# Paired in-chunk lookup matmuls, delayed lookups for the late tiles, and a ScalarE index blend in the tail

A Trainium2 kernel in Tile, reviewed for correctness before it was run.

## The reference

~~~python
import numpy as np
def setup_inputs():
    return {
        "x": np.random.randn(8192, 8192).astype(np.float32),
    }
def reference(x: np.ndarray) -> np.ndarray:
    return np.argmax(x, axis=1)
import numpy as _np_drawn
_drawn = setup_inputs
def setup_inputs():
    _np_drawn.random.seed(203429487)
    return _drawn()
~~~

## The kernel before

This version passed the check below.

~~~python
from contextlib import ExitStack
import concourse.bass as bass
import concourse.tile as tile
from concourse import bass_utils, mybir
from concourse._compat import with_exitstack
F32 = mybir.dt.float32
U32 = mybir.dt.uint32
I32 = mybir.dt.int32
ALU = mybir.AluOpType
AX = mybir.AxisListType
BF16 = mybir.dt.bfloat16
U16 = mybir.dt.uint16
ACTF = mybir.ActivationFunctionType
@with_exitstack
def kernel_body(
    ctx: ExitStack,
    tc: tile.TileContext,
    x: bass.AP,
    out: bass.AP,
):
    nc = tc.nc
    keep = tc.keep_in_program_order
    N, M = x.shape
    P = 128
    C = 128
    L = M // C
    H = L // 2
    R = 16
    NT = N // P
    lpool = ctx.enter_context(tc.tile_pool(name="lead", bufs=1))
    gpool = ctx.enter_context(tc.tile_pool(name="gathered", bufs=2))
    xpool = ctx.enter_context(tc.tile_pool(name="x_sbuf", bufs=5))
    epool = ctx.enter_context(tc.tile_pool(name="matches", bufs=2))
    opool = ctx.enter_context(tc.tile_pool(name="stored", bufs=1))
    spool = ctx.enter_context(tc.tile_pool(name="small", bufs=3))
    ppool = ctx.enter_context(tc.tile_pool(name="psum", bufs=1, space=bass.MemoryType.PSUM))
    oth = out.tensor
    def out_view(shape):
        return type(oth)(name=oth.name, shape=shape, dtype=I32, base_partition=oth.base_partition).ap()
    out_rows = out_view([NT, 2 * P])
    out_pairs = out_view([N, 2])
    x_flat = x.tensor.reshape([N * C, L]).ap()
    def iota(t, pattern, base, mult):
        nc.gpsimd.iota(out=t, pattern=pattern, base=base, channel_multiplier=mult,
                       allow_small_or_imprecise_dtypes=True)
    def pool_scalar(out, in0, scalar, op):
        keep(nc.gpsimd.tensor_scalar(out=out, in0=in0, scalar1=scalar, scalar2=None, op0=op))
    halves = lpool.tile([P, 2], F32)
    iota(halves, [[H, 2]], 0, 0)
    pool_scalar(halves, halves, 1.0 / L, ALU.mult)
    base = lpool.tile([P, NT], F32)
    iota(base, [[P * C, NT]], 0, C)
    ident = lpool.tile([P, P], F32)
    iota(ident, [[1, P]], 0, -1)
    tri = lpool.tile([P, P], BF16)
    pool_scalar(tri, ident, 0.0, ALU.is_ge)
    pool_scalar(ident, ident, 0.0, ALU.is_equal)
    ident_l = lpool.tile([P, P], F32)
    pool_scalar(ident_l, ident, float(L), ALU.mult)
    ident_b = lpool.tile([P, P], BF16)
    pool_scalar(ident_b, ident, 1.0, ALU.mult)
    ones = lpool.tile([1, P], BF16)
    nc.gpsimd.memset(ones, 1.0)
    place = lpool.tile([1, C], BF16)
    iota(place, [[-1, C]], 0, 0)
    sel_flat = lpool.tile([P, R, P + 1], BF16)
    nc.gpsimd.memset(sel_flat, 0.0)
    pool_scalar(sel_flat[:, :, 0:P].rearrange("p r (a b) -> p r a b", b=R)[:, :, :, 0],
                ident.rearrange("p (a r) -> p r a", r=R), 1.0, ALU.mult)
    sel = sel_flat.rearrange("p r q -> p (r q)")[:, 0:R * P].rearrange("p (r m) -> p r m", m=P)
    k_all = lpool.tile([P, NT], F32)
    k2_all = lpool.tile([P, NT], F32)
    o_last = lpool.tile([P, 2], I32)
    nc.gpsimd.memset(o_last, 0)
    pad = lpool.tile([P, 240], F32)
    nc.gpsimd.memset(pad, 0)
    def load_reduce(t, cm, loads, widths):
        assert sum(widths) <= M and sum(loads) == M
        xt = xpool.tile([P, M], F32, tag="xt")
        at = 0
        for w in loads:
            keep(nc.sync.dma_start(out=xt[:, at:at + w], in_=x[t * P:(t + 1) * P, at:at + w]))
            at += w
        at = 0
        for w in widths:
            c0, c1 = at // L, (at + w) // L
            keep(nc.vector.reduce_max(
                out=cm[:, c0:c1], in_=xt[:, at:at + w].rearrange("p (c l) -> p c l", l=L), axis=AX.X))
            at += w
        return xt
    def first_zero(dst, turned_ps, n):
        turned = spool.tile([n, P], BF16, tag=f"turned{n}")
        keep(nc.scalar.copy(out=turned, in_=turned_ps))
        run = ppool.tile([P, n], F32, tag=f"run{n}")
        nc.tensor.matmul(run, lhsT=turned, rhs=tri[0:n, 0:n], start=True, stop=False)
        nc.tensor.matmul(run, lhsT=ones, rhs=place[:, 0:n], start=False, stop=True)
        before = spool.tile([P, n], BF16, tag=f"before{n}")
        keep(nc.scalar.activation(out=before, in_=run, func=ACTF.Relu, accum_out=dst))
    def differ(out, vals, mx):
        keep(nc.scalar.activation(out=out, in_=vals, func=ACTF.Sign, bias=mx, scale=-1.0))
    def find_chunk(t, cm, xt):
        mx = spool.tile([P, 1], F32, tag="mx")
        keep(nc.vector.reduce_max(out=mx, in_=cm, axis=AX.X))
        dc = spool.tile([P, C], BF16, tag="dc")
        differ(dc, cm, mx)
        turned_ps = ppool.tile([C, P], F32, tag="turned_c")
        nc.tensor.matmul(turned_ps, lhsT=dc, rhs=ident_b, start=True, stop=True)
        k = k_all[:, t:t + 1]
        first_zero(k, turned_ps, C)
        idx = spool.tile([P, 2], U16, tag="idx")
        keep(nc.gpsimd.tensor_scalar(out=idx, in0=halves, scalar1=k, scalar2=float(L),
                                     op0=ALU.add, op1=ALU.mult))
        ga = gpool.tile([P, 2 * R, H], F32, tag="ga")
        keep(nc.gpsimd.indirect_copy(ga, xt.rearrange("p (n h) -> p n h", h=H), idx, i_know_this_is_slow=True))
        return mx, ga
    def pick_own(mx, ga):
        de = epool.tile([P, R, 2, H], BF16, tag="de")
        differ(de.rearrange("p r h l -> p h r l"), ga.rearrange("p (h r) l -> p h r l", h=2), mx)
        turned_ps = ppool.tile([L, P], F32, tag="turned_l")
        for r in range(R):
            nc.tensor.matmul(turned_ps, lhsT=de[:, r, :, :].rearrange("p h l -> p (h l)"),
                             rhs=sel[:, r, :], start=r == 0, stop=r == R - 1)
        return turned_ps
    def store(t0, n):
        ps = ppool.tile([n, P], F32, tag="ps")
        nc.tensor.matmul(ps, lhsT=k_all[:, t0:t0 + n], rhs=ident_l, start=True, stop=False)
        nc.tensor.matmul(ps, lhsT=k2_all[:, t0:t0 + n], rhs=ident, start=False, stop=True)
        o = opool.tile([n, P, 2], I32, tag=f"o{t0}")
        nc.gpsimd.memset(o, 0)
        keep(nc.scalar.copy(out=o[:, :, 0:1], in_=ps.unsqueeze(2)))
        keep(nc.scalar.dma_start(out=out_rows[t0:t0 + n, :], in_=o.rearrange("t p two -> t (p two)")))
    waiting = []
    def find_place():
        if waiting:
            t, turned_ps = waiting.pop()
            first_zero(k2_all[:, t:t + 1], turned_ps, L)
    for t in range(63):
        cm = spool.tile([P, C], F32, tag="cm")
        if t < 54:
            loads = [M]
        elif t < 60:
            loads = [M // 2] * 2
        else:
            loads = [[4096, 2048, 2048], [3072, 3072, 2048], [3072, 2048, 2048, 1024]][t - 60]
        xt = load_reduce(t, cm, loads, loads)
        mx, ga = find_chunk(t, cm, xt)
        find_place()
        waiting.append((t, pick_own(mx, ga)))
        if t == 61:
            store(0, 60)
    Z = 1280
    A = M - Z
    cm63 = spool.tile([P, A // L], F32, tag="cm63")
    w = [2048] * 2 + [1024] * 2 + [768]
    xt = load_reduce(63, cm63, w + [Z], w)
    m8 = spool.tile([P, 8], F32, tag="m8")
    keep(nc.vector.max(out=m8, in_=cm63))
    c8 = spool.tile([P, 8], U32, tag="c8")
    keep(nc.vector.max_index(out=c8, in_max=m8, in_values=cm63))
    idx63 = spool.tile([P, 1], U32, tag="idx63")
    keep(nc.vector.tensor_tensor(out=idx63, in0=c8[:, 0:1], in1=base[:, 63:64], op=ALU.add))
    ga63 = spool.tile([P, L], F32, tag="ga63")
    keep(nc.gpsimd.indirect_dma_start(
        out=ga63, out_offset=None, in_=x_flat[:, :],
        in_offset=bass.IndirectOffsetOnAxis(ap=idx63[:, :1], axis=0)))
    at_c = spool.tile([P, 1], F32, tag="at_c")
    keep(nc.scalar.activation(out=at_c, in_=c8[:, 0:1], func=ACTF.Copy, scale=float(L)))
    find_place()
    store(60, 3)
    z8 = spool.tile([P, 8], F32, tag="z8")
    keep(nc.vector.max(out=z8, in_=xt[:, A:M]))
    zi = spool.tile([P, 8], U32, tag="zi")
    keep(nc.vector.max_index(out=zi, in_max=z8, in_values=xt[:, A:M]))
    first = spool.tile([P, 1], F32, tag="first")
    keep(nc.vector.tensor_tensor(out=first, in0=m8[:, 0:1], in1=z8[:, 0:1], op=ALU.is_ge))
    at_z = spool.tile([P, 1], F32, tag="at_z")
    keep(nc.vector.tensor_scalar(out=at_z, in0=zi[:, 0:1], scalar1=float(A), scalar2=None, op0=ALU.add))
    at = spool.tile([P, 1], F32, tag="at")
    keep(nc.vector.tensor_tensor(out=at, in0=at_c, in1=at_z, op=ALU.subtract))
    keep(nc.vector.scalar_tensor_tensor(out=at, in0=at, scalar=first, in1=at_z, op0=ALU.mult, op1=ALU.add))
    l8 = spool.tile([P, 8], U32, tag="l8")
    keep(nc.vector.max_index(out=l8, in_max=m8, in_values=ga63))
    keep(nc.vector.scalar_tensor_tensor(out=o_last[:, 0:1], in0=l8[:, 0:1], scalar=first, in1=at,
                                        op0=ALU.mult, op1=ALU.add))
    nc.sync.dma_start(out=out_pairs[63 * P:, :], in_=o_last)
_INS = ['x']
_OUTS = [((8192,), 'int64')]
def kernel(**inputs):
    import numpy as _np
    import concourse.bacc as _bacc
    import concourse.tile as _tile
    from concourse import mybir as _mybir
    from concourse.bass_utils import run_bass_kernel_spmd as _run
    nc = _bacc.Bacc("TRN2", target_bir_lowering=False, num_devices=1)
    arrays, args = {}, []
    for name in _INS:
        a = _np.ascontiguousarray(inputs[name])
        if a.dtype.kind in "iu":
            a = a.astype(_np.int64)
        arrays[f"in_{name}_dram"] = a
        args.append(nc.dram_tensor(f"in_{name}_dram", a.shape, _mybir.dt.from_np(a.dtype), kind="ExternalInput").ap())
    for i, (shape, dtype) in enumerate(_OUTS):
        dt = _mybir.dt.from_np(_np.dtype(dtype))
        args.append(nc.dram_tensor(f"out_{i}_dram", shape, dt, kind="ExternalOutput").ap())
    with _tile.TileContext(nc) as tc:
        kernel_body(tc, *args)
    r = _run(nc, [arrays], core_ids=[0])
    got = tuple(r.results[0][f"out_{i}_dram"] for i in range(len(_OUTS)))
    return got[0]
~~~

## The change

The change halves the TensorE work of picking each row's own gathered chunk. Two chunk slots go into one 128-column stationary operand, and a block-diagonal prefix sum with a parity-dependent offset keeps only the row's own half. Near the end of the run, each tile's lookup is issued after the first reduction of the next tile, so VectorE is not held up behind it. In the last tile, the choice between the two column ranges moves to ScalarE, and the last grouped store goes out on the sync queue.

~~~diff
--- before.py
+++ after.py
@@ -62,20 +62,36 @@
     ones = lpool.tile([1, P], BF16)
     nc.gpsimd.memset(ones, 1.0)
     place = lpool.tile([1, C], BF16)
     iota(place, [[-1, C]], 0, 0)
-    sel_flat = lpool.tile([P, R, P + 1], BF16)
-    nc.gpsimd.memset(sel_flat, 0.0)
-    pool_scalar(sel_flat[:, :, 0:P].rearrange("p r (a b) -> p r a b", b=R)[:, :, :, 0],
-                ident.rearrange("p (a r) -> p r a", r=R), 1.0, ALU.mult)
-    sel = sel_flat.rearrange("p r q -> p (r q)")[:, 0:R * P].rearrange("p (r m) -> p r m", m=P)
+    tri_two = lpool.tile([P, 2, L], BF16)
+    nc.gpsimd.memset(tri_two, 0.0)
+    for j in range(2):
+        pool_scalar(tri_two[j * L:(j + 1) * L, j, :], tri[j * L:(j + 1) * L, j * L:(j + 1) * L], 1.0, ALU.mult)
+    place_two = lpool.tile([2, 2, L], F32)
+    iota(place_two, [[1, 2], [0, L]], 0, -1)
+    keep(nc.gpsimd.tensor_tensor(out=place_two, in0=place_two, in1=place_two, op=ALU.mult))
+    pool_scalar(place_two, place_two, -2.0 * L, ALU.mult)
+    place_l = lpool.tile([2, 2, L], F32)
+    iota(place_l, [[0, 2], [-1, L]], 0, 0)
+    place_b = lpool.tile([2, 2, L], BF16)
+    keep(nc.gpsimd.tensor_tensor(out=place_b, in0=place_two, in1=place_l, op=ALU.add))
+    parity_f = lpool.tile([2, P // 2, 2], F32)
+    iota(parity_f, [[0, P // 2], [1, 2]], 0, -1)
+    parity = lpool.tile([2, P], BF16)
+    pool_scalar(parity.rearrange("j (a b) -> j a b", b=2), parity_f, 0.0, ALU.is_equal)
+    sel = lpool.tile([P, R // 2, P], BF16)
+    nc.gpsimd.memset(sel, 0.0)
+    for r in range(R // 2):
+        pool_scalar(sel[:, r, :].rearrange("p (a b) -> p a b", b=R)[:, :, 2 * r:2 * r + 2],
+                    ident.rearrange("p (a b) -> p a b", b=R)[:, :, 2 * r:2 * r + 2], 1.0, ALU.mult)
     k_all = lpool.tile([P, NT], F32)
     k2_all = lpool.tile([P, NT], F32)
     o_last = lpool.tile([P, 2], I32)
     nc.gpsimd.memset(o_last, 0)
-    pad = lpool.tile([P, 240], F32)
+    pad = lpool.tile([P, 184], F32)
     nc.gpsimd.memset(pad, 0)
-    def load_reduce(t, cm, loads, widths):
+    def load_reduce(t, cm, loads, widths, after_first=lambda: None):
         assert sum(widths) <= M and sum(loads) == M
         xt = xpool.tile([P, M], F32, tag="xt")
         at = 0
         for w in loads:
@@ -85,17 +101,19 @@
         for w in widths:
             c0, c1 = at // L, (at + w) // L
             keep(nc.vector.reduce_max(
                 out=cm[:, c0:c1], in_=xt[:, at:at + w].rearrange("p (c l) -> p c l", l=L), axis=AX.X))
+            if at == 0:
+                after_first()
             at += w
         return xt
-    def first_zero(dst, turned_ps, n):
-        turned = spool.tile([n, P], BF16, tag=f"turned{n}")
+    def first_zero(dst, turned_ps, sums, places, of):
+        turned = spool.tile([P, P], BF16, tag="turned")
         keep(nc.scalar.copy(out=turned, in_=turned_ps))
-        run = ppool.tile([P, n], F32, tag=f"run{n}")
-        nc.tensor.matmul(run, lhsT=turned, rhs=tri[0:n, 0:n], start=True, stop=False)
-        nc.tensor.matmul(run, lhsT=ones, rhs=place[:, 0:n], start=False, stop=True)
-        before = spool.tile([P, n], BF16, tag=f"before{n}")
+        run = ppool.tile([P, P], F32, tag="run")
+        nc.tensor.matmul(run, lhsT=turned, rhs=sums, start=True, stop=False)
+        nc.tensor.matmul(run, lhsT=of, rhs=places, start=False, stop=True)
+        before = spool.tile([P, P], BF16, tag="before")
         keep(nc.scalar.activation(out=before, in_=run, func=ACTF.Relu, accum_out=dst))
     def differ(out, vals, mx):
         keep(nc.scalar.activation(out=out, in_=vals, func=ACTF.Sign, bias=mx, scale=-1.0))
     def find_chunk(t, cm, xt):
@@ -105,9 +123,9 @@
         differ(dc, cm, mx)
         turned_ps = ppool.tile([C, P], F32, tag="turned_c")
         nc.tensor.matmul(turned_ps, lhsT=dc, rhs=ident_b, start=True, stop=True)
         k = k_all[:, t:t + 1]
-        first_zero(k, turned_ps, C)
+        first_zero(k, turned_ps, tri, place, ones)
         idx = spool.tile([P, 2], U16, tag="idx")
         keep(nc.gpsimd.tensor_scalar(out=idx, in0=halves, scalar1=k, scalar2=float(L),
                                      op0=ALU.add, op1=ALU.mult))
         ga = gpool.tile([P, 2 * R, H], F32, tag="ga")
@@ -115,44 +133,50 @@
         return mx, ga
     def pick_own(mx, ga):
         de = epool.tile([P, R, 2, H], BF16, tag="de")
         differ(de.rearrange("p r h l -> p h r l"), ga.rearrange("p (h r) l -> p h r l", h=2), mx)
-        turned_ps = ppool.tile([L, P], F32, tag="turned_l")
-        for r in range(R):
-            nc.tensor.matmul(turned_ps, lhsT=de[:, r, :, :].rearrange("p h l -> p (h l)"),
-                             rhs=sel[:, r, :], start=r == 0, stop=r == R - 1)
+        turned_ps = ppool.tile([2 * L, P], F32, tag="turned_l")
+        for r in range(R // 2):
+            nc.tensor.matmul(turned_ps, lhsT=de[:, 2 * r:2 * r + 2, :, :].rearrange("p r h l -> p (r h l)"),
+                             rhs=sel[:, r, :], start=r == 0, stop=r == R // 2 - 1)
         return turned_ps
     def store(t0, n):
         ps = ppool.tile([n, P], F32, tag="ps")
         nc.tensor.matmul(ps, lhsT=k_all[:, t0:t0 + n], rhs=ident_l, start=True, stop=False)
         nc.tensor.matmul(ps, lhsT=k2_all[:, t0:t0 + n], rhs=ident, start=False, stop=True)
         o = opool.tile([n, P, 2], I32, tag=f"o{t0}")
         nc.gpsimd.memset(o, 0)
         keep(nc.scalar.copy(out=o[:, :, 0:1], in_=ps.unsqueeze(2)))
-        keep(nc.scalar.dma_start(out=out_rows[t0:t0 + n, :], in_=o.rearrange("t p two -> t (p two)")))
+        keep((nc.sync if t0 else nc.scalar).dma_start(out=out_rows[t0:t0 + n, :], in_=o.rearrange("t p two -> t (p two)")))
     waiting = []
     def find_place():
         if waiting:
             t, turned_ps = waiting.pop()
-            first_zero(k2_all[:, t:t + 1], turned_ps, L)
+            first_zero(k2_all[:, t:t + 1], turned_ps, tri_two.rearrange("p j l -> p (j l)"),
+                       place_b.rearrange("i j l -> i (j l)"), parity)
+    def look_up(t, cm, xt):
+        mx, ga = find_chunk(t, cm, xt)
+        find_place()
+        waiting.append((t, pick_own(mx, ga)))
+    last = None
     for t in range(63):
         cm = spool.tile([P, C], F32, tag="cm")
         if t < 54:
             loads = [M]
-        elif t < 60:
+        elif t < 61:
             loads = [M // 2] * 2
         else:
-            loads = [[4096, 2048, 2048], [3072, 3072, 2048], [3072, 2048, 2048, 1024]][t - 60]
-        xt = load_reduce(t, cm, loads, loads)
-        mx, ga = find_chunk(t, cm, xt)
-        find_place()
-        waiting.append((t, pick_own(mx, ga)))
-        if t == 61:
+            loads = [[3072, 3072, 2048], [M // 4] * 4][t - 61]
+        xt = load_reduce(t, cm, loads, loads, (lambda: look_up(*last)) if t > 54 else lambda: None)
+        if t == 62:
             store(0, 60)
+        last = (t, cm, xt)
+        if t < 54 or t == 62:
+            look_up(*last)
     Z = 1280
     A = M - Z
     cm63 = spool.tile([P, A // L], F32, tag="cm63")
-    w = [2048] * 2 + [1024] * 2 + [768]
+    w = [2048] * 2 + [1024] * 2 + [512, 256]
     xt = load_reduce(63, cm63, w + [Z], w)
     m8 = spool.tile([P, 8], F32, tag="m8")
     keep(nc.vector.max(out=m8, in_=cm63))
     c8 = spool.tile([P, 8], U32, tag="c8")
@@ -162,23 +186,24 @@
     ga63 = spool.tile([P, L], F32, tag="ga63")
     keep(nc.gpsimd.indirect_dma_start(
         out=ga63, out_offset=None, in_=x_flat[:, :],
         in_offset=bass.IndirectOffsetOnAxis(ap=idx63[:, :1], axis=0)))
-    at_c = spool.tile([P, 1], F32, tag="at_c")
-    keep(nc.scalar.activation(out=at_c, in_=c8[:, 0:1], func=ACTF.Copy, scale=float(L)))
+    c_a = spool.tile([P, 1], F32, tag="c_a")
+    keep(nc.scalar.activation(out=c_a, in_=c8[:, 0:1], func=ACTF.Copy, scale=float(L), bias=-float(A)))
     find_place()
-    store(60, 3)
     z8 = spool.tile([P, 8], F32, tag="z8")
     keep(nc.vector.max(out=z8, in_=xt[:, A:M]))
+    first = spool.tile([P, 1], F32, tag="first")
+    keep(nc.vector.tensor_tensor(out=first, in0=m8[:, 0:1], in1=z8[:, 0:1], op=ALU.is_ge))
     zi = spool.tile([P, 8], U32, tag="zi")
     keep(nc.vector.max_index(out=zi, in_max=z8, in_values=xt[:, A:M]))
-    first = spool.tile([P, 1], F32, tag="first")
-    keep(nc.vector.tensor_tensor(out=first, in0=m8[:, 0:1], in1=z8[:, 0:1], op=ALU.is_ge))
-    at_z = spool.tile([P, 1], F32, tag="at_z")
-    keep(nc.vector.tensor_scalar(out=at_z, in0=zi[:, 0:1], scalar1=float(A), scalar2=None, op0=ALU.add))
+    other = spool.tile([P, 1], F32, tag="other")
+    keep(nc.scalar.activation(out=other, in_=first, func=ACTF.Copy, scale=-1.0, bias=1.0))
+    at_c = spool.tile([P, 1], F32, tag="at_c")
+    keep(nc.scalar.activation(out=at_c, in_=c_a, func=ACTF.Copy, scale=first, bias=float(A)))
+    store(60, 3)
     at = spool.tile([P, 1], F32, tag="at")
-    keep(nc.vector.tensor_tensor(out=at, in0=at_c, in1=at_z, op=ALU.subtract))
-    keep(nc.vector.scalar_tensor_tensor(out=at, in0=at, scalar=first, in1=at_z, op0=ALU.mult, op1=ALU.add))
+    keep(nc.scalar.activation(out=at, in_=zi[:, 0:1], func=ACTF.Identity, scale=other, bias=at_c))
     l8 = spool.tile([P, 8], U32, tag="l8")
     keep(nc.vector.max_index(out=l8, in_max=m8, in_values=ga63))
     keep(nc.vector.scalar_tensor_tensor(out=o_last[:, 0:1], in0=l8[:, 0:1], scalar=first, in1=at,
                                         op0=ALU.mult, op1=ALU.add))
~~~

## The check

The check is the build for the chip, then a run in the instruction-level simulator with its race detector on. The run must end, and the outputs must be finite and agree with the reference within bounds. The ways it can end:

A. it passes
B. a data race: two accesses to the same memory (SBUF, PSUM or DRAM) that nothing orders, a PSUM bank conflict among them
C. a semaphore race: a wait that different increments can meet, or an increment or clear that is not ordered with a wait and can change what the wait sees
D. deadlock or hang: instructions wait on each other for ever, whether the build finds the cycle, the simulator stops, or the run times out
E. NaN or inf turns up in an output or on the way
F. wrong values: finite, but they differ from the reference by more than the check allows
G. a read of memory that was never written or still holds another tile's data, or an access out of bounds
H. the build refuses the kernel: no space, an operand or instruction that the hardware rules do not allow, or a check of the builder such as low-precision accumulation
I. the chip stops the program with an error

## The review, before the run

**Paired pick.** `de[:, 2 * r:2 * r + 2, :, :]` is contiguous in `[P, R, 2, H]`, so `"p r h l -> p (r h l)"` is a valid 128-column `lhsT`. `sel[p, r, m]` is 1 where p = m and (m % 16)//2 = r. Summed over 8 matmuls, row (j, l) of `turned_ps` for column m holds `de[m, 2*((m%16)//2)+j, l]`. The row's own chunk is therefore the half j = m % 2.

**Prefix sum.** `tri_two` is zeroed, then gets two 64×64 triangles on matching partitions.
- `place_two` is (j−i)², then times −128, giving 0 or −128. Adding −l gives −191 at the lowest, and integers of that size are exact in bf16.
- `parity[i, p]` is 1 where p % 2 = i.
- Own half: count − l is 1 before the first zero and ≤ 0 from it on.
- Other half: at most (l+1) − 128 − l = −127, which Relu removes.
- The accumulated sum is the position in the chunk. The chunk search still uses `tri`, `place` and `ones` at n = 128.

**PSUM.** The tags are `turned_c`, `run`, `turned_l` and `ps`, which is four banks at `bufs=1`. `run` now serves both searches. In `look_up` the chunk search finishes with its Relu before `find_place` writes the next `run`. `find_place` also copies `turned_l` out before `pick_own` rewrites it. Each group begins with `start=True` in its own bank; with each reader ahead of the next write, there is no slot cycle.

**SBUF.** In the constant pool, 4128 + 960 bytes leave. 256 + 512 + 512 + 256 + 512 + 256 + 2048 + 736 = 5088 come in, so the total is unchanged. The whole is about 193 KB per partition, under the usable 208 KiB.

**Delayed lookups.**
- Tiles 0–53 are looked up at once. Tile 54 waits for tile 55, and so on; tile 61 runs inside 62, and 62 runs at the end of its own trip.
- The lambda reads `last` while it is still the previous tile, because `last = (t, cm, xt)` follows the load.
- `cm` has three slots and needs two. `xt` has five; tile 59's load waits for tile 54's gather, which needs only tile 55's first part.
- The load widths 3072+3072+2048 and 4×2048 each total 8192 and are multiples of 64.

**Stores.** At `store(0, 60)`, `look_up(61)` has already placed tile 60, so columns 0–59 of `k_all` and `k2_all` are all written. `look_up(62)` places 61, and the later `find_place()` places 62 before `store(60, 3)`. The sync DMA for rows 60–62 and the final one for row block 63 cover disjoint DRAM elements.

**Tail.** 2048·2 + 1024·2 + 512 + 256 = 6912 = A.
- `c_a` = 64c − A, and `at_c` = `c_a`·first + A. `other` = 1 − first, and `at` = zi·other + `at_c`.
- With first = 1, `at` is 64c, and l8 is added. With first = 0, `at` is zi + A, and l8 is multiplied by zero.
- `l8[:, 0]` is always found, because `ga63` is the chunk that holds `m8[:, 0]`. All values are exact in fp32.
- ScalarE now reads its own results as input, scale and bias; Tile tracks these like any other read. The kept orders on VectorE (z8, first, zi, l8) and ScalarE (c_a, other, at_c, store copy, at) form no cycle.

**Uninitialised data.** `tri_two` and `sel` are memset before their partial writes. The other new constants are fully written by iota or by an elementwise operation.

**Least trusted place.** `func=ACTF.Copy, scale=first, bias=float(A)` combines a per-partition scale with a nonzero immediate bias on Copy. The Trainium skill's "ScalarE: Activation LUTs" page says ACTIVATE computes func(scale·in + bias), with immediate or pointer operands. The code uses immediate biases with Copy and a pointer bias only with Identity and `Sign`. A builder restriction, or a Copy that ignores its bias, would be the way this fails.

Chances: A 87%, B 2%, C 1%, D 2%, E 1%, F 3%, G 1%, H 3%, I 0%.

Forecast: A.

## The result

The version passed the check. It also gave the right result on a Trainium2 chip.

## Why

The run passed, so the lines below explain a result that is known. No variant with a part left out is shown, so each slip named here is worked out from the code and was not run.

**Own half against neighbour's half.** The paired matmul puts two chunks into 128 rows of `turned_ps`, and only the row's own chunk may count. `sel` is 1 only where p = m and the slot pair is the one holding m % 16, so each column receives one `Sign` value per row. The own half is j = m % 2, which is what `parity` encodes. `tri_two` is block-diagonal, so the two halves are counted apart. With offset −l, the own half gives 1 before the first zero and at most 0 from there on.

In the other half `Sign` gives at most 1, whatever the other slot of the pair gathered. Its count is therefore at most l + 1, and with −128 − l added the total is at most −127. `Relu` removes it. Using `tri` for `sums` would have added the j = 0 count into the j = 1 half and spoiled odd rows. Swapped parity would have counted the place in the other slot of the pair. The offset itself has wide slack, because any clearly negative value serves.

**bf16 constants.** The own half needs 0 to −63 and the other half reaches −191. All are integers below 256 in size, hence exact in bf16.

**Zero fill.** `nc.gpsimd.memset(sel, 0.0)` and the memset of `tri_two` come before partial writes. Without them the matmuls would read bytes never written.

**Shared PSUM.** `run` has one slot and now serves both searches. The code order is chunk search, its `Relu`, then `find_place()`. Tiles of one tag are first written in that order, and Tile makes the second wait for the first one's reader. `turned_l` is copied out in `find_place()` before `pick_own` rewrites it. The four tags take four of eight banks, and each group opens with `start=True` in its own bank.

**Delayed lookups.** Trips 0–53 look up their own tile, trips 55–62 look up the tile before, and trip 62 also looks up its own. That is 54 + 8 + 1 = 63 lookups, one per tile, in order. `last` is reassigned only after `load_reduce` returns, so the lambda sees the previous tile. Two `cm` tiles are live against three slots. The load for tile 59 needs tile 54's slot. That slot is freed by a gather that waits for tile 55's first part, which is earlier on the sync queue, so no cycle closes.

**Stores.** At `store(0, 60)` in trip 62, `look_up(61)` has already placed tile 60. The same store after the load in trip 60 would have read column 59 of `k2_all` unwritten. `store(60, 3)` follows the `find_place()` that fills column 62.

**Tail blend.** With `first` = 1, `at_c` = (64c − A) + A = 64c and `other` = 0. With `first` = 0, `at_c` = A and `other` = 1, giving zi + A. If `Copy` ignored its immediate bias, `other` would be −1 for `first` = 1 and the index would come out as 64c − zi + l8. The passing values therefore show the bias took effect. The widths sum to 6912 = A, so `cm63` has its 108 columns filled.

The evidence does not settle how the kernel behaves on inputs with ties or NaN, nor whether `Copy` with a pointer bias would build. No run of either is shown.

## On a chip

A simulator pass leaves open whether the chip's ScalarE gives an exact 0 from `Sign` only at the maximum, and the stated result for `Copy` with a pointer scale and an immediate bias. The Trainium skill's "ScalarE activation tables: per-element evaluation and per-set limits" supports the arithmetic in general: one fused multiply-add in fp32, then special results for ±0, with bias and scale as immediates or pointers. It does not list the results of `Sign`, and it says that Copy gets operand handling of its own in the compiler back end without saying what that is. For this kernel the run on a Trainium2 chip gave the right result.

## The review in hindsight

The forecast of A was right. The deciding step was the bound "Other half: at most (l+1) − 128 − l = −127, which Relu removes", together with the own-half count. With this Relu sum, two chunks can share one matmul only if the foreign half leaves no positive term.

The trip accounting also held: "`look_up(61)` has already placed tile 60" closes the risk of an unwritten column in `store(0, 60)`.

There is one small gap. For the least trusted line, `func=ACTF.Copy, scale=first, bias=float(A)`, it leaned on the general formula. The kernel before held a `Copy` with an immediate scale only, so the 3% left for a builder refusal was reasonable.

## What to carry to other kernels

When two work items are packed into one matmul, bound what the unwanted half can contribute at its worst, including values of the other sign, and check that the step after it removes all of it. When work is delayed by one loop trip, list which trip handles each item, then check every later reader of a column against that list. When one PSUM tag with a single slot takes over two uses, confirm that the first use's reader comes before the second use's first write in the code.
